# Transformer block with mLSTM, neighbourhood attention, memory attention and MLP

A Trainium2 kernel in Tile, and a series of changes to it. Each change is traced through the code, then its result is given.

Phase 1 runs `block_a` over four blocks of 512 tokens: TensorE projects the input with hi/lo split operands (`mm3`), ScalarE and VectorE evacuate PSUM, and results go to DRAM scratch (`self.scr`). Phase 2 runs the mLSTM chunks together with the remaining gate projections, and phase 3 runs the gates left over, mixes the branches and runs the MLP. Small jobs and generator streams (query/key norms, memory attention, row statistics) are interleaved by `tick()`, which the matmul groups call between `k` steps and which pops one entry of `self.jobs` each time. PE instructions keep code order under `manual_schedule`; Tile orders the rest mainly through tile dependencies and the slots of each tag, such as two "ev" slots in phases 1 and 2.

## The inputs

The reference program's inputs, by name, type and shape:

~~~text
x: float32 [1, 2048, 1024]
mem: float32 [1, 256, 1024]
g_mix: float32 [1, 1024]
w_in: float32 [1, 1024, 5648]
conv_w: float32 [1, 5, 512]
conv_b: float32 [1, 512]
b_igate: float32 [1, 2, 4]
b_fgate: float32 [1, 2, 4]
g_mlstm: float32 [1, 512]
w_proj_mlstm: float32 [1, 512, 1024]
g_na_q: float32 [1, 32]
g_na_k: float32 [1, 32]
rpb: float32 [1, 8, 15, 31]
w_proj_na: float32 [1, 256, 1024]
g_mem: float32 [1, 1024]
w_mem_kv: float32 [1, 1024, 512]
g_mem_q: float32 [1, 64]
g_mem_k: float32 [1, 64]
w_proj_mem: float32 [1, 256, 1024]
w_out: float32 [1, 1024, 1024]
g_ffn: float32 [1, 1024]
w_up: float32 [1, 1024, 4096]
w_down: float32 [1, 4096, 1024]
~~~

## The kernel

This version passes the check below. Parts that the changes do not touch are left out, as marked.

~~~python
import contextlib
import functools
import numpy as np
import concourse.bass as bass
from concourse import mybir
F32 = mybir.dt.float32
F32R = mybir.dt.float32r
BF16 = mybir.dt.bfloat16
AF = mybir.ActivationFunctionType
ALU = mybir.AluOpType
AX = mybir.AxisListType
PSUM = bass.MemoryType.PSUM
DRAM = bass.MemoryType.DRAM
D = 1024
S = 2048
TB = 512
LOW, LATER, LATER_A, SOON = 100, 60, 60, 40
START_2, ROWS_2 = 20, 8
ALONE = 6
CUT = 384
PAD = 256
EV = {1: 2, 2: 2, 3: 8}
XT = 2
PREP_V = 2
RMS_0, MEM_LOAD = 2, 2
NA_LATER, NA_VALUES = 5, 3
NAB = 4
LATER_3 = 4
STORE = 'sync'
WSP, WRAW, AHEAD = 5, 3, 5
NB = S // TB
SCRATCH = 1024
EPS = 1e-6
NEG = -1e30
FF = 4096
ROWS, GW = 32, 64
GATES_1, GATES_2 = [2, 3], [1, 0]
SPILL = [0, 1]
NA_RATE = {0: 1, 1: 1, 2: 1, 3: 2}
def units(g):
    def navm(w):
        return [(np.concatenate([w[q:q + 256, 2064:2576], w[q:q + 256, 1536:1552]], axis=1)
                 .reshape(2, 128, 528).transpose(1, 0, 2), 2) for q in range(0, 1024, 256)]
    def ch(w):
        return [(w[:, c:c + 128].reshape(8, 128, 128).transpose(1, 0, 2), 8) for c in range(0, w.shape[1], 128)]
    def tok(w):
        return [(w[q:q + 256, c:c + 512].reshape(2, 128, 512).transpose(1, 0, 2), 2)
                for c in range(0, w.shape[1], 512) for q in range(0, w.shape[0], 256)]
    win = g["w_in"]
    return dict(w_mem_kv=tok(g["w_mem_kv"]), naqk=tok(win[:, 1552:2064]), qk=ch(win[:, 0:512]),
                v=tok(win[:, 512:1024]),
                gate=ch(win[:, 2576:5648]), o=tok(win[:, 1024:1536]),
                proj=ch(np.concatenate([g["w_proj_mlstm"], g["w_proj_na"], g["w_proj_mem"]])),
                w_out=ch(g["w_out"]), up=ch(g["w_up"]), down=tok(g["w_down"]), navm=navm(win))
# ... lines 55 to 62 left out
class Body:
    def __init__(self, tc, a):
        self.tc, self.nc, self.a = tc, tc.nc, a
        self.n = 0
        self.later, self.ahead = LATER, AHEAD
        self.streams, self.qkq, self.memq, self.aux_end = [], [], [], False
        self.na_ready, self.na_end, self.na_rate, self.tk = [], False, 1, 0
        self.na_v, self.na_vfree, self.scored = [], 2, False
        self.jobs, self.out, self.split = [], (), ()
        self.wplan, self.wready = self.plan(), []
    def t(self, tag, shape, bufs, dt=F32):
        self.n += 1
        return self.p_a.tile(list(shape), dt, name=f"{tag}_{self.n}", tag=tag, bufs=bufs)
    def ev(self):
        return self.t("ev", [128, 512], self.ev_bufs)
    def store(self, dst, src):
        getattr(self.nc, STORE).dma_start(dst, src)
    def ps(self, tag, shape=(128, 512)):
        self.n += 1
        return self.p_ps.tile(list(shape), F32, name=f"{tag}_{self.n}", tag=tag, padded_shape=[128, 512] if len(shape) == 2 else None)
    def tick(self):
        f = self.jobs.pop(0) if self.jobs else None
        if f:
            f()
        with self.queued(self.out):
            for g in list(self.streams):
                try:
                    next(g)
                except StopIteration:
                    self.streams.remove(g)
        self.tk = (self.tk + 1) % 4
    def drain(self):
        while self.streams:
            self.tick()
    def unit_stream(self, q, lanes):
        live = [None] * len(lanes)
        while q or any(live) or not self.aux_end:
            for i, ticks in enumerate(lanes):
                if self.tk not in ticks:
                    continue
                while live[i] or q:
                    live[i] = live[i] or q.pop(0)
                    try:
                        next(live[i])
                        break
                    except StopIteration:
                        live[i] = None
            yield
    def plan(self):
        u = unit_index()
        self.down = u["down"]
        out = []
        for b in range(NB):
            for n in ("naqk", "qk") + ("w_mem_kv",) * (b == 0) + ("navm", "v"):
                out += u[n]
            if b in GATES_1:
                out += u["gate"]
            out += u["o"]
        out += u["gate"] + u["gate"][:ALONE]
        up = [(u["up"][j][0], u["up"][j + 1][0], "sums") for j in range(0, FF // 128, 2)]
        return out + (u["proj"] + u["w_out"] + up) * (NB // 2)
    def fetch(self, parts=1):
        nc = self.nc
        entry = self.wplan.pop(0)
        if len(entry) == 3:
            self.wready.append(self.fetch_sums(*entry[:2]))
            return
        i, nk = entry
        self.n += 1
        raw = self.p_w.tile([128, 1056], F32, name=f"wr_{self.n}", tag="wraw", bufs=WRAW)
        w = self.p_ws.tile([128, 2112], F32R, name=f"ws_{self.n}", tag="wsp", bufs=WSP)
# ... lines 134 to 151 left out
    def fetch_sums(self, i0, i1):
        nc = self.nc
        raw, ops = [], {}
        for i in (i0, i1):
            self.n += 1
            r = self.p_w.tile([128, 1056], F32, name=f"wr_{self.n}", tag="wraw", bufs=WRAW)[:, :1024]
# ... lines 158 to 160 left out
        for names in (("a11", "s2"), ("s1", "s3"), ("a12", "a22"), ("s4",)):
            self.n += 1
            w = self.p_ws.tile([128, 2112], F32R, name=f"ws_{self.n}", tag="wsp", bufs=WSP)
# ... lines 164 to 184 left out
    def take(self, n=4):
        size = lambda: sum(4 if isinstance(w, dict) else 1 for w in self.wready)
        while (len(self.wready) < n or size() < n + self.ahead) and self.wplan:
            self.fetch()
        w, self.wready = self.wready[:n], self.wready[n:]
        return w
    def mm3(self, out, lhs, rhs, first, last, more=False):
        mm = self.nc.tensor.matmul
        if more:
            mm = functools.partial(mm, skip_group_check=True)
        mm(out, lhs[0], rhs[0], start=first, stop=False)
        mm(out, lhs[0], rhs[1], start=False, stop=False)
        mm(out, lhs[1], rhs[0], start=False, stop=last)
    def run(self):
        tc = self.tc
        with tc.tile_pool(name="ws", bufs=1) as self.p_ws, \
             tc.tile_pool(name="h", bufs=1) as self.p_h, \
             tc.tile_pool(name="w", bufs=1) as self.p_w, \
             tc.tile_pool(name="c", bufs=1) as self.p_c, \
             tc.tile_pool(name="dr", bufs=1, space=DRAM) as self.p_d:
            self.pad(self.p_ws, 128)
            with tc.manual_schedule(engines={mybir.EngineType.PE}):
                self.phases()
    def pad(self, pool, n):
        self.n += 1
        self.nc.vector.memset(pool.tile([128, n // 4], F32, name=f"pad_{self.n}"), 0.0)
    def psum(self, fn, **bufs):
        with self.tc.tile_pool(name="ps" + fn.__name__, bufs=1, space=PSUM) as pool:
            self.p_ps = PsPool(pool, bufs)
            fn()
    def phases(self):
# ... lines 216 to 218 left out
        with tc.tile_pool(name="x", bufs=1) as self.p_x, \
             tc.tile_pool(name="p1", bufs=1) as self.p_a:
            self.ev_bufs = EV[1]
            self.psum(self.phase_1, mm=2, tr=3, mx=3)
        with tc.tile_pool(name="b", bufs=1) as self.p_b:
            self.pad(self.p_b, PAD)
            with tc.tile_pool(name="p2", bufs=1) as self.p_a:
                self.ev_bufs = EV[2]
                self.psum(self.phase_2, mm=2, pn=2, mx=4)
            with tc.tile_pool(name="p3", bufs=1) as self.p_a:
                self.ev_bufs = EV[3]
                self.psum(self.phase_3, mm=8)
    def consts(self):
        nc, a = self.nc, self.a
        ct = lambda name, shape, dt=F32: self.p_c.tile(shape, dt, name=name)
        self.ident = ct("ident", [128, 128])
        nc.vector.memset(self.ident, 0.0)
        nc.gpsimd.affine_select(out=self.ident, in_=self.ident, compare_op=ALU.not_equal, fill=1.0,
                                base=0, pattern=[[-1, 128]], channel_multiplier=1)
        self.ones = ct("ones", [128, 128])
        nc.vector.memset(self.ones, 1.0)
        self.mhalf = ct("mhalf", [128, 16])
        nc.vector.memset(self.mhalf, -0.5)
        self.gbc = ct("gbc", [128, D])
    def scratch(self):
        d = lambda name, shape, dt=F32: self.p_d.tile(shape, dt, name=name)
        self.scr = dict(
            qk=d("s_qk", [128, 4, S]),
            v=[d(f"s_v{b}", [TB, 512]) for b in range(NB)],
            og=[d(f"s_o{b}", [TB, 512]) for b in range(NB)],
            gate=[d(f"s_g{b}", [24, 128, TB]) for b in range(NB)],
            rb=d("s_rb", [128, TB]),
            qs=d("s_qs", [128, 8, 2, 2, 2, 128]),
            ks=d("s_ks", [128, 2, 2, S]),
            vna=d("s_vna", [2, ROWS, 40, 256]),
            hf=[d(f"s_hf{c}", [128, 512]) for c in range(S // 128)],
            sk=[d(f"s_sk{c}", [128, 6, 128]) for c in range(S // 128)],
            hna=d("s_hna", [128, 2, 2, S]),
            hmem=d("s_hmem", [128, 2, 2, S]),
            ig=d("s_ig", [8, S]),
            fg=d("s_fg", [8, S]),
            lf=d("s_lf", [8, S]),
            w=[[d(f"s_w{i}{b}", [4, TB]) for b in range(NB)] for i in range(2)],
            r=[[d(f"s_r{i}{b}", [4, 4, 128]) for b in range(NB)] for i in range(2)],
            hm=[d(f"s_hm{b}", [128, 8, TB]) for b in range(NB)],
            hT={b: d(f"s_hT{b}", [128, 2, 8, TB]) for b in SPILL},
            x2=[d(f"s_x2{b}", [8, 128, TB]) for b in range(NB)],
            a=[[d(f"s_a{i}{q}", [128, 3, 2, TB]) for q in range(FF // 512)] for i in range(NB // 2)],
            s=[[d(f"s_s{i}{q}", [128, 4, 2, TB]) for q in range(FF // 512)] for i in range(NB // 2)],
            t=[d(f"s_t{q}", [128, 2, 2, 2, 512]) for q in range(FF // 512)],
        )
    def rstd(self, ss, n, tag, factor=1.0):
# ... lines 271 to 273 left out
        r = self.sm_pool(tag).tile([128, k], F32, name=f"rs_{self.n}", tag="rs" + tag, bufs=4)
# ... lines 275 to 277 left out
    def small(self, k, tag):
        self.n += 1
        return self.sm_pool(tag).tile([128, k], F32, name=f"sm_{self.n}", tag=f"sm{tag}{k}", bufs=9 if k < 16 else 6)
    def sm_pool(self, tag):
        return self.p_a if tag == "l" else self.p_c
    def phase_1(self):
        nc, a = self.nc, self.a
        p_a = self.p_a
        nc.scalar.activation(p_a.tile([128, 16], F32, name="warm"), self.mhalf, AF.Exp)
        self.xorder = [(b, t) for b in range(1, NB) for t in range(4)]
        self.xhs = []
        self.hT = self.p_h.tile([128, 2, 8, TB], F32R, name="hT", tag="hT", bufs=1)
        self.streams = [self.unit_stream(self.qkq, [(1, 3)]), self.unit_stream(self.memq, [(3,), (3,)]), self.na_stream()]
        w = self.first_loads()
        self.bif = p_a.tile([16, 1], F32, name="bif")
        nc.sync.dma_start(self.bif, a["b_if"])
        cw = p_a.tile([128, 4, 6], F32, name="cw")
        nc.sync.dma_start(cw, a["conv_wb"])
        self.cw = p_a.tile([128, 4, 6], F32, name="cws")
        nc.vector.tensor_scalar(self.cw[:, 0:2], cw[:, 0:2], 1.0 / 16, None, ALU.mult)
        nc.vector.tensor_scalar(self.cw[:, 2:4], cw[:, 2:4], 0.5, None, ALU.mult)
        self.nsb = [p_a.tile([128, 480], F32, name=f"nsb{i}") for i in range(3)]
        for x in self.nsb:
            nc.vector.memset(x, 0.0)
        self.halo = p_a.tile([128, 4, 4], F32, name="halo")
        nc.vector.memset(self.halo, 0.0)
        gna = p_a.tile([128, 2], F32, name="gna_raw")
        nc.sync.dma_start(gna, a["g_na"])
        self.gna = p_a.tile([128, 2], F32, name="gna")
# ... lines 307 to 314 left out
    def prep_x(self):
        if self.xorder:
# ... lines 317 to 320 left out
            for k in range(8):
                nc.vector.scalar_tensor_tensor(xt[:, k], xt[:, k], self.gmix[:, k:k + 1], rb, ALU.mult, ALU.mult)
            self.xhs.append((xt, t))
    def trans_x(self, later=1):
        if self.xhs:
            xh, t = self.xhs.pop(0)
            self.jobs += [None] * (later - len(self.jobs) - 1)
            for g in range(2):
                self.jobs.append(lambda g=g: self.split_part(xh[:, 4 * g:4 * g + 4], self.hT, t, g))
    def split_part(self, p, dst, t, g):
        nc = self.nc
        hi = dst[:, 0, 4 * g:4 * g + 4, t * 128:(t + 1) * 128]
        lo = dst[:, 1, 4 * g:4 * g + 4, t * 128:(t + 1) * 128]
        nc.scalar.activation(hi, p, AF.Copy)
        nc.vector.tensor_tensor(lo, p, hi.bitcast(F32), ALU.subtract)
    def rms_x(self, b):
        nc = self.nc
        ss = self.small(4, "x")
        load = lambda t: self.x_tile(self.a["x"][b * TB + t * 128:b * TB + t * 128 + 128])
        xs = [load(0)]
        yield
        xs.append(load(1))
        for t in range(4):
            yield
            xt = xs[t]
            nc.scalar.activation(xt, xt, AF.Square, accum_out=ss[:, t:t + 1])
            if t < 2:
                xs.append(load(t + 2))
        yield
        r = self.rstd(ss, D, "x")
        yield
        self.rb = self.gbc[:, b % 2 * TB:(b % 2 + 1) * TB]
        dg = self.t("zna", [128, 512], 4).rearrange("p (t c) -> p t c", t=4)
        nc.vector.tensor_tensor(dg, self.ident.unsqueeze(1).to_broadcast([128, 4, 128]),
                                r.unsqueeze(2).to_broadcast([128, 4, 128]), ALU.mult)
        for _ in range(4):
            yield
        p = self.ps("tr")
        nc.tensor.matmul(p, self.ones, dg.rearrange("p t c -> p (t c)"), start=True, stop=True)
        nc.scalar.activation(self.rb, p, AF.Copy)
    def x_tile(self, src):
        self.n += 1
        xt = self.p_x.tile([128, D], F32, name=f"xt_{self.n}", tag="xt", bufs=XT)
        self.nc.sync.dma_start(xt, src)
        return xt
    def lhs_tok(self, hT, k, t):
        sl = slice(t * 128, (t + 1) * 128)
        return hT[:, 0, k, sl], hT[:, 1, k, sl]
    def tok_group(self, lhsT, w, t, cols=slice(0, 512), every=2):
        p = self.ps("mm")[:, :cols.stop - cols.start]
        for k in range(8):
            wk = w[k // 2]
            self.mm3(p, self.lhs_tok(lhsT, k, t), (wk[:, 0, k % 2, cols], wk[:, 1, k % 2, cols]), k == 0, k == 7)
            if k % every == every - 1:
                self.tick()
        return p
    def ch_group(self, w, rhs, cuts=(0, TB)):
        p = self.ps("mm")
        for c0, c1 in zip(cuts, cuts[1:]):
            for k in range(8):
                self.mm3(p[:, c0:c1], (w[:, 0, k], w[:, 1, k]), (rhs[:, 0, k, c0:c1], rhs[:, 1, k, c0:c1]), k == 0, k == 7)
                if k % 2 and c0 == 0:
                    self.tick()
        return p
    def block_a(self, b):
        nc, a = self.nc, self.a
        hT = self.hT
        rt = lambda t: self.r0[:, t:t + 1] if b == 0 else 1.0
        w = self.take(4) if b else ()
        for t in range(4) if b else ():
# ... lines 391 to 393 left out
            z = self.t("zna", [128, 512], 4)
            self.out = nc.scalar.activation(z, p, AF.Copy).ins,
            self.qkq.append(self.na_qk(b, t, z.rearrange("p (a b) -> p a b", b=32)))
        if b == 0:
            mem = self.mem_load()
            self.jobs += [lambda: next(mem, None)] * 16
        if b + 1 < NB:
            rms = self.rms_x(b + 1)
            self.jobs += [lambda: next(rms, None), None] * 8 + [lambda: next(rms, None)] * 5
        if b in SPILL:
            for k in range(8):
                self.jobs += [lambda k=k: self.store(self.scr["hT"][b][:, :, k], hT[:, :, k].bitcast(F32)), None]
        for c in range(4):
            self.conv(b, c, self.ch_group(self.take(1)[0], hT))
        if b == 0:
            self.mem_kv()
        w = self.take(4)
        zif = self.t("zif", [128, 4, 16], 1)
        for t in range(4):
            p = self.tok_group(hT, w, t, slice(0, 256), 4)
            s = self.ev()[:, 0:256]
            self.out = nc.scalar.activation(s, p, AF.Copy, scale=rt(t)).ins,
            for half in range(2):
                for r in range(2):
                    p0 = r * 64 + half * 24
                    self.store(self.scr["vna"][half, 8 * b + 2 * t + r], s[p0:p0 + 40])
            p = self.tok_group(hT, w, t, slice(256, 528), 4)
            z = self.t("zm", [128, 256], 4)
            v = nc.vector.tensor_scalar(z, p[:, 0:256], rt(t), None, ALU.mult) if b == 0 else nc.vector.tensor_copy(z, p[:, 0:256])
            self.out = v.ins, nc.scalar.activation(zif[:, t], p[:, 256:272], AF.Copy, scale=rt(t)).ins
            self.memq.append(self.mem_unit(b, t, z))
        for g in {0: [0], 1: [1, 2], 2: [3, 4], 3: [5, 6, 7]}[b]:
            self.na_ready.append(g)
        self.jobs += [None, None, lambda: self.if_rows(b, zif)]
        w, sums = self.take(4), None
        for t in range(4):
            if t == PREP_V and b + 1 < NB and b not in GATES_1:
                self.prep_x()
            p = self.tok_group(hT, w, t)
            s = self.ev()
            self.out = nc.scalar.activation(s, p, AF.Copy, scale=rt(t)).ins,
            self.store(self.scr["v"][b][t * 128:(t + 1) * 128], s)
            if b == NB - 1 and t % 2 == 0:
                sums = sums or self.sums_down(15)
                sums = next(sums, None) and sums
        if b in GATES_1:
            sums, qs = None, list(range(7)) if b + 1 < NB else list(range(7, 15))
            for j in range(24):
                if j == 22 and b + 1 < NB:
                    self.prep_x()
                self.gate(b, j)
                if j < 21 or b + 1 == NB:
                    if j % 3 != 2:
                        sums = sums or self.sums_down(qs.pop(0))
                        sums = next(sums, None) and sums
        gml = self.gbc[:, b % 2 * TB:(b % 2 + 1) * TB]
        nc.sync.dma_start(gml, a["g_mlstm"])
        w = self.take(4)
        for t in range(4):
# ... lines 453 to 457 left out
            s = self.ev()
            self.out = nc.scalar.activation(s, p, AF.Tanh, scale=0.5 if b else self.r0[:, 4 + t:5 + t]).ins,
            nc.vector.scalar_tensor_tensor(s, s, 1.0, gml, ALU.add, ALU.mult)
            self.store(self.scr["og"][b][t * 128:(t + 1) * 128], s)
            if b == NB - 1:
                ts = slice(t * 128, (t + 1) * 128)
# ... lines 464 to 470 left out
    def sums_down(self, q):
        nc = self.nc
        r = [self.x_tile(self.a["w_units"][self.down[half * FF // 256 + q][0]]) for half in range(2)]
        yield True
        prio = self.tc.cur_priority
        self.tc.cur_priority = prio + LOW
# ... lines 477 to 479 left out
        for half in range(2):
            self.store(self.scr["t"][q // 2][:, half, :, q % 2], r[half].rearrange("p (n c) -> p n c", n=2))
        self.tc.cur_priority -= LOW
    def if_rows(self, b, zif):
        nc = self.nc
        p = self.ps("tr", (128, 4, 128))
        for t in range(4):
            nc.tensor.transpose(p[0:16, t], zif[:, t], self.ident)
        s = self.ev()
        nc.scalar.activation(s[0:16], p[0:16].rearrange("p a b -> p (a b)"), AF.Identity, bias=self.bif)
        for j, name in enumerate(("ig", "fg")):
            self.store(self.scr[name][:, b * TB:(b + 1) * TB], s[8 * j:8 * j + 8])
    def gate(self, b, j, w=None, hT=None, cuts=(0, TB)):
        p = self.ch_group(w or self.take(1)[0], hT or self.hT, cuts)
        s = self.ev()
        if b == 0:
            self.out = self.nc.vector.tensor_tensor(s, p, self.rb, ALU.mult).ins,
            self.nc.scalar.activation(s, s, AF.Tanh, scale=0.5)
        else:
            self.out = self.nc.scalar.activation(s, p, AF.Tanh, scale=0.5).ins,
        self.store(self.scr["gate"][b][j], s)
    def late_gates(self, more):
        while self.gq and more():
            i, j, new, cuts = self.gq.pop(0)
            if new:
                self.gw, = self.take(1)
            self.gate(GATES_2[i], j, self.gw, self.h2[i], cuts)
    def phase_2(self):
        nc, a = self.nc, self.a
        hB = self.p_b.tile([128, 2, 8, TB], F32R, name="hB", tag="B", bufs=1)
        load = lambda k: nc.sync.dma_start(hB[:, :, k].bitcast(F32), self.scr["hT"][GATES_2[1]][:, :, k])
        self.jobs += [None] * 4
        for k in range(8):
            self.jobs += [lambda k=k: load(k), None]
        self.rb = self.gbc[:, 0:TB]
        nc.sync.dma_start(self.rb, self.scr["rb"])
# ... lines 516 to 519 left out
        whole = (0, TB)
        self.gq = [(0, j, True, whole) for j in range(ALONE)]
        self.gq[0] = (0, 0, True, (0, CUT, TB))
        for j in range(ALONE, 24):
            self.gq += [(0, j, True, whole), (1, j, False, whole)]
        self.gq += [(1, j, True, whole) for j in range(ALONE)]
        self.late_gates(lambda: self.streams)
        self.drain()
    def ml_stream(self):
        rows = self.ml_rows(0)
        for tick in range(START_2):
            if tick >= ROWS_2:
                next(rows, None)
            yield
        slot = 0
        dirs = [list(range(16)), list(range(15, -1, -1))]
        live = [[], []]
        when = {0: [3, 2], 1: [1], 2: [], 3: [3, 1, 2, 1, 2, 3, 1, 0]}
        d = 0
        while any(dirs) or any(live[0]) or any(live[1]):
            c = dirs[d].pop(0) if dirs[d] else None
            if slot % 8 == 3 and slot < 24:
                rows = self.ml_rows(slot // 8 + 1)
            slot += 1
            live[d] = [None if c is None else self.ml_chunk(d, c)] + live[d][:3]
            for tick in range(4):
                for age in when[tick]:
                    if age < len(live[d]) and live[d][age]:
                        next(live[d][age], None)
                if tick < 3:
                    next(rows, None)
                yield
            if len(live[d]) == 4:
                live[d][3] = None
            d = 1 - d
    def conv(self, b, c, p):
        nc = self.nc
        last = b == NB - 1
        n = TB + 2 if last else TB
        self.n += 1
        z = self.p_a.tile([128, TB + 6], F32, name=f"cz_{self.n}", tag="cz", bufs=3)
# ... lines 561 to 571 left out
        y = self.p_a.tile([128, TB + 2], F32, name=f"cy_{self.n}", tag="cy", bufs=2)[:, :n]
# ... lines 573 to 575 left out
        th = self.p_a.tile([128, TB + 2], F32, name=f"ct_{self.n}", tag="cy", bufs=2)[:, :n]
# ... lines 577 to 582 left out
    def ml_consts(self):
        nc, p = self.nc, self.p_a
        t = lambda name, shape, dt=F32: p.tile(shape, dt, name=name)
# ... lines 586 to 596 left out
    def row(self, tag, shape, bufs=2):
        self.n += 1
        return self.p_a.tile(list(shape), F32, name=f"{tag}_{self.n}", tag=tag, bufs=bufs)
    def quarters(self):
        x = self.ev()
        return [x[:, i * 128:i * 128 + 128] for i in range(4)]
# ... lines 603 to 617 left out
    def ml_rows(self, n):
        nc = self.nc
        ig, lf, bs, m, w = self.pack
        cm, a, r = m[:, 1:TB + 1], ig, bs
        dirs = [(d, n if d == 0 else 3 - n, slice(32 * d, 32 * d + 4)) for d in range(2)]
        rev = lambda d, x: x[:, ::-1] if d else x
        for d, b, hs in dirs:
            for x, name in ((lf, "lf"), (ig, "ig")):
                nc.sync.dma_start(x[hs], self.scr[name][4 * d:4 * d + 4, b * TB:(b + 1) * TB])
        for _ in range(4):
            yield
        for d, _, hs in dirs:
            nc.vector.tensor_tensor_scan(rev(d, bs[hs]), self.reset[hs], rev(d, lf[hs]), 0.0, ALU.mult, ALU.add)
            yield
        for d, _, hs in dirs:
            ce = m[hs, 0:1] if d == 0 else m[hs, TB + 1:TB + 2]
            carry = self.carry[hs]
            nc.vector.tensor_copy(ce, carry)
            nc.vector.tensor_tensor_scan(rev(d, cm[hs]), rev(d, lf[hs]), rev(d, ig[hs]), ce, ALU.add, ALU.max)
            nc.vector.tensor_copy(carry, m[hs, TB:TB + 1] if d == 0 else m[hs, 1:2])
            yield
        nc.vector.tensor_tensor(a, ig, bs, ALU.subtract)
        nc.vector.tensor_tensor(r, bs, cm, ALU.subtract)
        for d, b, hs in dirs:
            self.store(self.scr["r"][d][b].rearrange("c h t -> h c t"), r[hs].rearrange("h (c t) -> h c t", t=128))
        yield
        for d, _, hs in dirs:
            ms = (m[hs, 0:TB] if d == 0 else m[hs, 2:TB + 2]).rearrange("p (c t) -> p c t", t=128)
            ms = ms[:, :, 0:1] if d == 0 else ms[:, :, 127:128]
            nc.vector.tensor_tensor(w[hs].rearrange("p (c t) -> p c t", t=128), r[hs].rearrange("p (c t) -> p c t", t=128),
                                    ms.to_broadcast([4, 4, 128]), ALU.add)
        nc.scalar.activation(w, w, AF.Exp)
        for d, b, hs in dirs:
            self.store(self.scr["w"][d][b], w[hs])
        for d, b, hs in dirs:
            yield
            p = self.ps("mx", (128, 4, 128))
            for c in range(4):
                for x, col in ((cm, 0), (a, 4)):
                    nc.tensor.transpose(p[:, c, col:col + 4], x[hs, c * 128:(c + 1) * 128], self.ident[hs, hs])
            em, ac = self.row(f"r_em{d}", (128, 4, 4)), self.row(f"r_a{d}", (128, 4, 4))
            nc.scalar.activation(em, p[:, :, 0:4], AF.Exp, scale=-1.0)
            nc.vector.tensor_copy(ac, p[:, :, 4:8])
            self.rows[d, b] = dict(em=em, ac=ac)
# ... lines 662 to 667 left out
    def behind(self):
        return self.queued(self.marks)
    def ml_chunk(self, d, c):
# ... lines 671 to 676 left out
        R = self.rows[d, b]
# ... lines 678 to 742 left out
        C = self.state[d]
# ... lines 744 to 802 left out
    def na_qk(self, b, t, z):
        nc = self.nc
        sq = self.t("sq", [128, 16, 32], 1)
        r0 = self.r0[:, t:t + 1] if b == 0 else 1.0
        nc.scalar.activation(sq, z, AF.Square, scale=r0)
        ss = self.small(16, "q")
        nc.vector.tensor_reduce(ss, sq, AX.X, ALU.add)
        r = self.rstd(ss, 32, "q")
        if b == 0:
            nc.gpsimd.tensor_scalar(r, r, r0, None, ALU.mult)
        yield
        yield
        yield
        nc.gpsimd.tensor_tensor(z, z, r.unsqueeze(2).to_broadcast([128, 16, 32]), ALU.mult)
        yield
        yield
        pt = self.ps("tr", (128, 4, 128))
        zf = z.rearrange("p a b -> p (a b)")
        for i in range(4):
            nc.tensor.transpose(pt[:, i], zf[:, i * 128:(i + 1) * 128], self.ident)
        if t % 2 == 0:
            self.stq = self.t("stq", [128, 2, 2, 2, 128], 1, F32R)
        rows = slice(t % 2 * 64, t % 2 * 64 + 64)
        g = self.gna[:, 0:1]
        for hg in range(2):
            pv = pt[:, hg].rearrange("p (r f c) -> p f r c", r=2, f=2)
            hi, lo = (self.stq[:, hg, l, :, rows].rearrange("p f (r c) -> p f r c", r=2) for l in range(2))
            nc.scalar.activation(hi, pv, AF.Copy, scale=g)
            for f in range(2):
                nc.vector.scalar_tensor_tensor(lo[:, f], pv[:, f], g, hi[:, f].bitcast(F32), ALU.mult, ALU.subtract)
        if t % 2 == 1:
            fl = lambda x: x.rearrange("p a b c d -> p (a b c d)")
            self.store(fl(self.scr["qs"][:, 2 * b + t // 2]), fl(self.stq).bitcast(F32))
        stk = self.t("stk", [128, 2, 2, 128], 1, F32R)
        g = self.gna[:, 1:2]
        nc.scalar.activation(stk[:, :, 0], pt[:, 2:4], AF.Copy, scale=g)
        nc.vector.scalar_tensor_tensor(stk[:, :, 1], pt[:, 2:4], g, stk[:, :, 0].bitcast(F32), ALU.mult, ALU.subtract)
        t0 = b * TB + t * 128
        self.store(self.scr["ks"][:, :, :, t0:t0 + 128].rearrange("p a b t -> p (a b) t"),
                   stk.rearrange("p a b t -> p (a b) t").bitcast(F32))
# ... lines 843 to 893 left out
    def na_load_qk(self, g, hg, kr0, nr):
        nc = self.nc
        q = self.p_a.tile([96, 4, 256], F32R, name=f"naq{g}_{hg}", tag="naq", bufs=2)
        k = self.p_a.tile([96, 4, 11 * 64], F32R, name=f"nak{g}_{hg}", tag="nak", bufs=2)
# ... lines 898 to 916 left out
    def na_load_v(self):
# ... lines 918 to 924 left out
        vt = self.p_a.tile([120, 4, 128], F32, name=f"nav{g}_{hg}_{half}", tag="nav", bufs=2)
# ... lines 926 to 930 left out
    def na_bias(self, u, h):
        bias = self.p_a.tile([128, 440], F32, name=f"nab{u['g']}_{u['hg']}_{u['half']}_{h}", tag="nab", bufs=NAB)
# ... lines 933 to 983 left out
    def first_loads(self):
# ... lines 985 to 988 left out
        self.gmix = p_a.tile([128, 8], F32, name="gmix")
        nc.scalar.dma_start(self.gmix, a["gT_mix"])
        xs = [p_a.tile([128, 4 * 704], F32, name=f"xs{i}", tag="nak", bufs=2)[:, :2 * D].rearrange("p (t c) -> p t c", t=2) for i in range(2)]
# ... lines 992 to 1012 left out
        for t in range(4):
            self.n += 1
            x = self.x_tile(a["x"][t * 128:t * 128 + 128]) if t < 2 else p_a.tile([128, D], F32, name=f"xr{t}", tag="naq", bufs=2)
            if t > 1:
                nc.sync.dma_start(x, a["x"][t * 128:t * 128 + 128])
            self.xr.append(x)
        for k in range(8):
            split(1, k)
        w = self.take(4)
        gq = p_a.tile([128, 2], F32, name="gmqk_raw")
        nc.sync.dma_start(gq, a["g_mem_qk"])
        self.gmqk = p_a.tile([128, 2], F32, name="gmqk")
        nc.vector.tensor_scalar(self.gmqk[:, 0:1], gq[:, 0:1], 0.125, None, ALU.mult)
        nc.vector.tensor_copy(self.gmqk[:, 1:2], gq[:, 1:2])
        self.gmem = p_a.tile([128, 8], F32, name="gmem")
        nc.sync.dma_start(self.gmem, a["g_mem"])
        self.mk = p_a.tile([128, 2, 2, 256], F32R, name="mk")
        self.mv = p_a.tile([128, 2, 256], F32, name="mv")
        self.r0 = p_a.tile([128, 8], F32, name="r0")
        return w
    def first_rms(self):
        nc = self.nc
        ss = self.small(4, "x")
        for t, x in enumerate(self.xr):
            nc.scalar.activation(x, x, AF.Square, accum_out=ss[:, t:t + 1])
            yield
        r = self.rstd(ss, D, "x")
        nc.gpsimd.tensor_copy(self.r0[:, 0:4], r)
        nc.gpsimd.tensor_scalar(self.r0[:, 4:8], r, 0.5, None, ALU.mult)
        yield
        self.rb0 = self.gbc[:, 0:TB]
        dg = self.ev().rearrange("p (t c) -> p t c", t=4)
        nc.vector.tensor_tensor(dg, self.ident.unsqueeze(1).to_broadcast([128, 4, 128]),
                                r.unsqueeze(2).to_broadcast([128, 4, 128]), ALU.mult)
        for _ in range(7):
            yield
        p = self.ps("tr")
        nc.tensor.matmul(p, self.ones, dg.rearrange("p t c -> p (t c)"), start=True, stop=True)
        nc.scalar.activation(self.rb0, p, AF.Copy)
        self.store(self.scr["rb"], self.rb0)
    def first_tiles(self, w):
        nc, hT = self.nc, self.hT
        rms = self.first_rms()
        self.jobs += [None] * RMS_0 + [lambda: next(rms, None)] * 13
        zs = [self.t("zna", [128, 512], 4) for _ in range(4)]
        unit = lambda t: self.qkq.append(self.na_qk(0, t, zs[t].rearrange("p (a b) -> p a b", b=32)))
        ps = [self.ps("mx") for _ in range(2)]
        for k in range(8):
            wk = w[k // 2]
            for t in range(2):
                self.mm3(ps[t], self.lhs_tok(hT, k, t), (wk[:, 0, k % 2], wk[:, 1, k % 2]), k == 0, k == 7)
            self.tick()
        self.out = tuple(nc.scalar.activation(z, p, AF.Copy).ins for z, p in zip(zs, ps))
        for t in (2, 3):
            p = self.tok_group(hT, w, t)
            self.out = nc.scalar.activation(zs[t], p, AF.Copy).ins,
            unit(t - 2)
        unit(2)
        unit(3)
    def mem_load(self):
        nc, a, p_a = self.nc, self.a, self.p_a
        raw = [p_a.tile([128, D], F32, name=f"memT{i}", tag="naq", bufs=2) for i in range(2)]
# ... lines 1075 to 1078 left out
        self.memT = [p_a.tile([128, 4 * 704], F32R, name=f"memh{i}", tag="nak", bufs=2)[:, :2 * D].rearrange("p (k t) -> p k t", k=8)
# ... lines 1080 to 1082 left out
        for k in range(8):
            x, g = raw[k // 4][:, k % 4 * 256:k % 4 * 256 + 256], self.gmem[:, k:k + 1]
            hi, lo = (m[:, k] for m in self.memT)
            nc.scalar.activation(hi, x, AF.Copy, scale=g)
            nc.vector.scalar_tensor_tensor(lo, x, g, hi.bitcast(F32), ALU.mult, ALU.subtract)
            yield
# ... lines 1089 to 1092 left out
    def mem_kv(self):
        nc = self.nc
        w = self.take(4)
        ps = [self.ps("mx") for _ in range(2)]
        for k in range(8):
            wk = w[k // 2]
            for t in range(2):
                ts = slice(t * 128, (t + 1) * 128)
                self.mm3(ps[t], tuple(m[:, k, ts] for m in self.memT), (wk[:, 0, k % 2], wk[:, 1, k % 2]), k == 0, k == 7)
            self.tick()
        out = []
        for t, p in enumerate(ps):
            z = self.t("zm", [128, 256], 4)
            out.append(nc.scalar.activation(z, p[:, 0:256], AF.Copy).ins)
            out.append(nc.vector.tensor_copy(self.mv[:, t], p[:, 256:512]).ins)
            self.memq.append(self.mem_keys(t, z, self.rm[:, t:t + 1]))
        self.out = tuple(out)
    def mem_keys(self, t, z, rm):
        nc = self.nc
        nc.vector.tensor_scalar(z, z, rm, None, ALU.mult)
        nc.vector.tensor_scalar(self.mv[:, t], self.mv[:, t], rm, None, ALU.mult)
        yield from self.mem_norm(z)
        yield
        yield
        self.mem_trans(z, self.mk[:, :, :, t * 128:(t + 1) * 128], self.gmqk[:, 1:2])
    def mem_norm(self, z):
# ... lines 1119 to 1126 left out
        nc.gpsimd.tensor_tensor(z4, z4, r.unsqueeze(2).to_broadcast([128, 4, 64]), ALU.mult)
    def mem_trans(self, z, dst, g):
        nc = self.nc
        pt = self.ps("tr", (128, 4, 128))[:, 0:2]
        for p in range(2):
            nc.tensor.transpose(pt[:, p], z[:, p * 128:(p + 1) * 128], self.ident)
        nc.scalar.activation(dst[:, 0], pt, AF.Copy, scale=g)
        nc.vector.scalar_tensor_tensor(dst[:, 1], pt, g, dst[:, 0].bitcast(F32), ALU.mult, ALU.subtract)
    def mem_unit(self, b, t, z):
        nc = self.nc
        yield from self.mem_norm(z)
        yield
        q = self.t("mq", [128, 2, 2, 128], 2, F32R)
        self.mem_trans(z, q, self.gmqk[:, 0:1])
        yield
        es = []
        self.scored = True
        psc = [self.ps("mx", (128, 2, 256)) for _ in range(2)]
        for p in range(2):
            for i, (lq, lk) in enumerate(((0, 0), (0, 1), (1, 0))):
                for j in range(2):
                    js = slice(j * 64, j * 64 + 64)
                    nc.tensor.matmul(psc[j][:, p], q[js, lq, p], self.mk[js, lk, p], start=i == 0, stop=i == 2)
        nms, sms = ([self.small(2, "m") for _ in range(2)] for _ in range(2))
        for nm, pj in zip(nms, psc):
            nc.vector.tensor_reduce(nm, pj, AX.X, ALU.max, negate=True)
        for nm, sm, pj in zip(nms, sms, psc):
            e = self.t("me", [128, 2, 256], 4)
            for p in range(2):
                nc.scalar.activation(e[:, p], pj[:, p], AF.Exp, bias=nm[:, p:p + 1], accum_out=sm[:, p:p + 1])
            es.append(e)
        for e, sm in zip(es, sms):
            rs = self.small(2, "m")
            nc.vector.reciprocal(rs, sm)
            nc.vector.tensor_tensor(e, e, rs.unsqueeze(2).to_broadcast([128, 2, 256]), ALU.mult)
        yield
        yield
        ptp = []
        for e in es:
            tp = self.ps("tr", (128, 4, 128))
            for p in range(2):
                for kt in range(2):
                    nc.tensor.transpose(tp[:, 2 * p + kt], e[:, p, kt * 128:(kt + 1) * 128], self.ident)
            pT = self.t("mpT", [128, 4, 128], 4)
            nc.scalar.activation(pT, tp, AF.Copy)
            ptp.append(pT)
            yield
        po = self.ps("mx", (128, 4, 128))
        for p in range(2):
            for kt in range(2):
                for j in range(2):
                    h = 2 * p + j
                    nc.tensor.matmul(po[j * 64:(j + 1) * 64, p], self.mv[:, kt, h * 64:(h + 1) * 64], ptp[j][:, 2 * p + kt],
                                     start=kt == 0, stop=kt == 1, tile_position=(0, j * 64))
        ho = self.t("mho", [128, 2, 2, 128], 1, F32R)
        nc.scalar.activation(ho[:, 0], po[:, 0:2], AF.Copy)
        nc.vector.tensor_tensor(ho[:, 1], po[:, 0:2], ho[:, 0].bitcast(F32), ALU.subtract)
        t0 = b * TB + t * 128
        self.store(self.scr["hmem"][:, :, :, t0:t0 + 128], ho.bitcast(F32))
    def phase_3(self):
        nc, a = self.nc, self.a
        X = self.p_a.tile([128, 5, 2, 4, TB], F32R, name="X")
        self.X = {x: X[:, i] for i, x in enumerate(("b11", "t2", "t1", "t3", "b22"))}
        planes = lambda x: self.X[x].rearrange("p l k t -> p (l k) t")
        mix = [[planes("b11"), planes("t2")], [planes("t3"), planes("b22")]]
        self.gffn = self.p_a.tile([128, 8], F32, name="gffn")
        order = list(reversed(range(NB)))
        for j in range(2):
            self.load_mix(order[j], mix[j])
        nc.sync.dma_start(self.gffn, a["gT_ffn"])
        self.late_gates(lambda: True)
        B = self.p_b.tile([128, 2, 2, 4, TB], F32R, name="B", tag="B", bufs=1)
        self.X.update(b21=B[:, 0], t4=B[:, 1])
        for i in range(0, NB, 2):
            pair = order[i:i + 2]
            if i:
                self.hT = self.p_h.tile([128, 2, 8, TB], F32R, name="yT", tag="hT", bufs=1)
            yT = [[planes("b21"), planes("t4")], [self.hT[:, l] for l in range(2)]]
# ... lines 1205 to 1214 left out
    def load_mix(self, b, mix):
        ts = slice(b * TB, (b + 1) * TB)
        for k in range(0, 8, 2):
            for l in range(2):
                if k < 4:
                    src = self.scr["hm"][b][:, 4 * l + k:4 * l + k + 2]
                else:
                    src = self.scr["hna" if k < 6 else "hmem"][:, l, :, ts]
                self.nc.sync.dma_start(mix[l][:, k:k + 2].bitcast(F32), src)
# ... lines 1224 to 1279 left out
    def operands(self, x, half, j, k, kept):
# ... lines 1281 to 1284 left out
        stt = nc.vector.scalar_tensor_tensor
        def split(n, src, scale=None):
            if scale is None:
                nc.scalar.activation(part(n, 0), src, AF.Copy)
                nc.vector.tensor_tensor(part(n, 1), src, f32(n, 0), ALU.subtract)
            else:
                nc.scalar.activation(part(n, 0), src, AF.Copy, scale=scale)
                stt(part(n, 1), src, scale, f32(n, 0), ALU.mult, ALU.subtract)
        def less(src, n, scale=None):
            e = self.ev()
            if scale is None:
# ... lines 1296 to 1315 left out
    def up_tiles(self, i):
        u = self.p_h.tile([128, 8192], F32, name=f"u{i}", tag="hT", bufs=1)
# ... lines 1318 to 1361 left out
    def mlp_down(self, i, pair, then):
        nc = self.nc
        S, T, B = (lambda n: ("s", n)), (lambda h, n: ("t", h, n)), (lambda h, n: ("b", h, n))
# ... lines 1365 to 1367 left out
        acc = self.p_h.tile([128, 4, 4, 512], F32, name=f"acc{i}", tag="hT", bufs=1)
# ... lines 1369 to 1374 left out
        def fetch():
# ... lines 1376 to 1384 left out
            else:
                self.n += 1
                raws[1] = self.p_w.tile([128, 1056], F32, name=f"wr_{self.n}", tag="wraw", bufs=WRAW)[:, :1024].rearrange("p (u c) -> p u c", u=2)
# ... lines 1388 to 1443 left out
class PsPool:
    def __init__(self, pool, bufs):
        self.pool, self.bufs = pool, bufs
    def tile(self, shape, dt, name, tag, padded_shape=None):
        n = int(np.prod(shape[1:]))
        if tag not in self.bufs:
            tag = "mx"
        t = self.pool.tile([128, 512], dt, name=name, tag=tag, bufs=self.bufs[tag])
        t = t[:, :n]
        if len(shape) == 3:
            t = t.rearrange("p (a b) -> p a b", b=shape[2])
        return t
# ... lines 1456 to 1472 left out
def layout(inp):
# ... lines 1474 to 1481 left out
    return dict(
# ... lines 1483 to 1486 left out
        g_na=np.stack([np.tile(g["g_na_q"], 4), np.tile(g["g_na_k"], 4)], axis=1),
        g_mem_qk=np.stack([np.tile(g["g_mem_q"], 2), np.tile(g["g_mem_k"], 2)], axis=1),
        rpb=_rpb_layout(g["rpb"]))
def kernel(**inputs):
# ... lines 1491 to 1495 left out
    for k, v in layout({k: np.asarray(v) for k, v in inputs.items()}).items():
        v = np.ascontiguousarray(v)
        arrays[f"in_{k}_dram"] = v
        a[k] = nc.dram_tensor(f"in_{k}_dram", v.shape, mybir.dt.from_np(v.dtype), kind="ExternalInput").ap()
    a["out"] = nc.dram_tensor("out_0_dram", (D, S), F32, kind="ExternalOutput").ap()
# ... lines 1501 to 1505 left out
~~~

## The check

Each version is built for the chip and then run in the instruction-level simulator with its race detector on. The run must end, and the outputs must be finite and agree with the reference within bounds. A version can fail by a data race (a PSUM bank conflict among them), a semaphore race, a deadlock, NaN or inf, wrong values, a read of memory that it has not written, or a refusal by the build. The simulator fills memory that was never written with NaN and refuses most reads of bytes that still belong to an earlier tile. Tile gives a tile its slot at its first write; tiles of one tag take their slots in the order in which the code first writes them, while other ready work may be reordered; a deadlock over slots is found when the kernel is built.

## Change 1, to the kernel above

~~~diff
--- before.py
+++ after.py
@@ -353,7 +353,7 @@
         dg = self.t("zna", [128, 512], 4).rearrange("p (t c) -> p t c", t=4)
         nc.vector.tensor_tensor(dg, self.ident.unsqueeze(1).to_broadcast([128, 4, 128]),
                                 r.unsqueeze(2).to_broadcast([128, 4, 128]), ALU.mult)
-        for _ in range(4):
+        for _ in range(7):
             yield
         p = self.ps("tr")
         nc.tensor.matmul(p, self.ones, dg.rearrange("p t c -> p (t c)"), start=True, stop=True)
~~~

The change makes `rms_x` yield seven times instead of four between the multiply that fills `dg` and the `self.ones` matmul on it. Two things are to be checked: whether the `next(rms, None)` jobs queued in `block_a` carry `rms_x` through its last write of `self.rb` before `prep_x` reads it, and whether `dg` keeps its "zna" slot until that matmul has read it.

`block_a` queues `[lambda: next(rms, None), None] * 8 + [lambda: next(rms, None)] * 5`, which is 13 calls. `rms_x` yields once after `load(0)`, four times in its `t` loop, once before `rstd`, once after it, and now seven times after `dg`: 14 yields. The matmul and `nc.scalar.activation(self.rb, p, AF.Copy)` therefore belong to call 15, and call 13 stops at the sixth of the seven yields.

`dg` takes one of four "zna" slots. The matmul that would read it is never emitted, so no reader holds that slot and nothing is lost there.

Call 8 has already set `self.rb` to `gbc[:, 512:1024]` for block 1. `consts` allocates `gbc` without a memset, and block 0 uses columns 0:512 for `rb0` and `gml`. Block 0 reaches `t == PREP_V` after 16 + 8 + 16 + 8 = 48 ticks, past the 16 + 21 = 37 queued entries. There `prep_x` multiplies `xt[:, k]` by `rb`, reading the half of `gbc` that was never written.

Verdict: it reads memory that it has not written, or goes out of bounds.

Result: the version read memory that it had not written, or went out of bounds.

~~~text
RuntimeError: Attempt to read data for sbuf tensor gbc_82 (id: 10) accessed memory that's uninitialized
~~~

## Change 2, to the kernel above

~~~diff
--- before.py
+++ after.py
@@ -18,7 +18,7 @@
 START_2, ROWS_2 = 20, 8
 ALONE = 6
 CUT = 384
-PAD = 256
+PAD, PAD_C = 256, 288
 EV = {1: 2, 2: 2, 3: 8}
 XT = 2
 PREP_V = 2
@@ -68,6 +68,7 @@
         self.streams, self.qkq, self.memq, self.aux_end = [], [], [], False
         self.na_ready, self.na_end, self.na_rate, self.tk = [], False, 1, 0
         self.na_v, self.na_vfree, self.scored = [], 2, False
+        self.ticks, self.mem_at, self.held = 0, -1, []
         self.jobs, self.out, self.split = [], (), ()
         self.wplan, self.wready = self.plan(), []
     def t(self, tag, shape, bufs, dt=F32):
@@ -77,6 +78,12 @@
         return self.t("ev", [128, 512], self.ev_bufs)
     def store(self, dst, src):
         getattr(self.nc, STORE).dma_start(dst, src)
+    def stores(self):
+        for dst, src in self.held:
+            ins = getattr(self.nc, STORE).dma_start(dst, src).ins
+            self.tc.add_manual_dep(ins, self.last.name, mybir.DependencyInfo(
+                mybir.DependencyClass.NoSync, mybir.DependencyReason.DATA), reason="stores")
+        self.held = []
     def ps(self, tag, shape=(128, 512)):
         self.n += 1
         return self.p_ps.tile(list(shape), F32, name=f"{tag}_{self.n}", tag=tag, padded_shape=[128, 512] if len(shape) == 2 else None)
@@ -91,6 +98,7 @@
                 except StopIteration:
                     self.streams.remove(g)
         self.tk = (self.tk + 1) % 4
+        self.ticks += 1
     def drain(self):
         while self.streams:
             self.tick()
@@ -194,7 +202,7 @@
             mm = functools.partial(mm, skip_group_check=True)
         mm(out, lhs[0], rhs[0], start=first, stop=False)
         mm(out, lhs[0], rhs[1], start=False, stop=False)
-        mm(out, lhs[1], rhs[0], start=False, stop=last)
+        self.last = mm(out, lhs[1], rhs[0], start=False, stop=last).ins
     def run(self):
         tc = self.tc
         with tc.tile_pool(name="ws", bufs=1) as self.p_ws, \
@@ -240,6 +248,7 @@
         self.mhalf = ct("mhalf", [128, 16])
         nc.vector.memset(self.mhalf, -0.5)
         self.gbc = ct("gbc", [128, D])
+        self.pad(self.p_c, PAD_C)
     def scratch(self):
         d = lambda name, shape, dt=F32: self.p_d.tile(shape, dt, name=name)
         self.scr = dict(
@@ -380,6 +389,8 @@
             for k in range(8):
                 self.mm3(p[:, c0:c1], (w[:, 0, k], w[:, 1, k]), (rhs[:, 0, k, c0:c1], rhs[:, 1, k, c0:c1]), k == 0, k == 7)
                 if k % 2 and c0 == 0:
+                    if k == 3:
+                        self.stores()
                     self.tick()
         return p
     def block_a(self, b):
@@ -408,7 +419,7 @@
         if b == 0:
             self.mem_kv()
         w = self.take(4)
-        zif = self.t("zif", [128, 4, 16], 1)
+        zif = []
         for t in range(4):
             p = self.tok_group(hT, w, t, slice(0, 256), 4)
             s = self.ev()[:, 0:256]
@@ -418,10 +429,10 @@
                     p0 = r * 64 + half * 24
                     self.store(self.scr["vna"][half, 8 * b + 2 * t + r], s[p0:p0 + 40])
             p = self.tok_group(hT, w, t, slice(256, 528), 4)
-            z = self.t("zm", [128, 256], 4)
-            v = nc.vector.tensor_scalar(z, p[:, 0:256], rt(t), None, ALU.mult) if b == 0 else nc.vector.tensor_copy(z, p[:, 0:256])
-            self.out = v.ins, nc.scalar.activation(zif[:, t], p[:, 256:272], AF.Copy, scale=rt(t)).ins
-            self.memq.append(self.mem_unit(b, t, z))
+            z = self.t("zm", [128, 272], 4)
+            self.out = nc.scalar.activation(z, p, AF.Copy, scale=rt(t)).ins,
+            zif.append(z[:, 256:272])
+            self.memq.append(self.mem_unit(b, t, z[:, 0:256]))
         for g in {0: [0], 1: [1, 2], 2: [3, 4], 3: [5, 6, 7]}[b]:
             self.na_ready.append(g)
         self.jobs += [None, None, lambda: self.if_rows(b, zif)]
@@ -484,7 +495,7 @@
         nc = self.nc
         p = self.ps("tr", (128, 4, 128))
         for t in range(4):
-            nc.tensor.transpose(p[0:16, t], zif[:, t], self.ident)
+            nc.tensor.transpose(p[0:16, t], zif[t], self.ident)
         s = self.ev()
         nc.scalar.activation(s[0:16], p[0:16].rearrange("p a b -> p (a b)"), AF.Identity, bias=self.bif)
         for j, name in enumerate(("ig", "fg")):
@@ -497,7 +508,7 @@
             self.nc.scalar.activation(s, s, AF.Tanh, scale=0.5)
         else:
             self.out = self.nc.scalar.activation(s, p, AF.Tanh, scale=0.5).ins,
-        self.store(self.scr["gate"][b][j], s)
+        self.held.append((self.scr["gate"][b][j], s))
     def late_gates(self, more):
         while self.gq and more():
             i, j, new, cuts = self.gq.pop(0)
@@ -1102,7 +1113,7 @@
             self.tick()
         out = []
         for t, p in enumerate(ps):
-            z = self.t("zm", [128, 256], 4)
+            z = self.t("zm", [128, 272], 4)[:, 0:256]
             out.append(nc.scalar.activation(z, p[:, 0:256], AF.Copy).ins)
             out.append(nc.vector.tensor_copy(self.mv[:, t], p[:, 256:512]).ins)
             self.memq.append(self.mem_keys(t, z, self.rm[:, t:t + 1]))
@@ -1139,8 +1150,10 @@
         q = self.t("mq", [128, 2, 2, 128], 2, F32R)
         self.mem_trans(z, q, self.gmqk[:, 0:1])
         yield
+        while self.mem_at == self.ticks:
+            yield
         es = []
-        self.scored = True
+        self.scored, self.mem_at = True, self.ticks
         psc = [self.ps("mx", (128, 2, 256)) for _ in range(2)]
         for p in range(2):
             for i, (lq, lk) in enumerate(((0, 0), (0, 1), (1, 0))):
~~~

The change defers gate stores through `self.held` to a later `ch_group`, moves `zif` into widened "zm" tiles, spaces `mem_unit` scoring by tick and pads `p_c`. Two things are to be checked: whether columns 256:272 of each "zm" tile stay intact until `if_rows` transposes them, and whether every pair in `self.held` is stored before its "ev" slot is needed again or its pool closes.

One activation, `nc.scalar.activation(z, p, AF.Copy, scale=rt(t))`, writes all 272 columns of each "zm" tile of `block_a`. `mem_unit` is handed `z[:, 0:256]` and `if_rows` transposes `z[:, 256:272]`. The ranges are disjoint, and the slot is released only after both readers, so the gate columns stay intact.

`gate` calls `ch_group` first, and the diff's one `self.stores()` call sits there, at `k == 3`. The gate's own pair is appended afterwards by `self.held.append(...)`, so each pair waits for the next `ch_group`. `self.gq` ends with `(1, j, True, whole)` for j = 0 to 5, and `GATES_2[1]` is 0, so the last gate is `gate(0, 5)`.

Once `late_gates(lambda: True)` has emptied `self.gq`, the printed lines that call `ch_group`, the `conv` line of `block_a` and `gate`, are all behind. The pair for `scr["gate"][0][5]` remains in `self.held`. That store was the writer of this [128, 512] plane, so the plane keeps the simulator's NaN fill, and block 0's gating takes it as input.

Verdict: it produces NaN or inf.

Result: the version produced NaN or inf.

~~~text
NonfiniteError: s_g0_94 has 65536 nan elements, 100%
~~~

## Change 3, to the kernel above

~~~diff
--- before.py
+++ after.py
@@ -1044,7 +1044,7 @@
         dg = self.ev().rearrange("p (t c) -> p t c", t=4)
         nc.vector.tensor_tensor(dg, self.ident.unsqueeze(1).to_broadcast([128, 4, 128]),
                                 r.unsqueeze(2).to_broadcast([128, 4, 128]), ALU.mult)
-        for _ in range(7):
+        for _ in range(4):
             yield
         p = self.ps("tr")
         nc.tensor.matmul(p, self.ones, dg.rearrange("p t c -> p (t c)"), start=True, stop=True)
@@ -1053,7 +1053,7 @@
     def first_tiles(self, w):
         nc, hT = self.nc, self.hT
         rms = self.first_rms()
-        self.jobs += [None] * RMS_0 + [lambda: next(rms, None)] * 13
+        self.jobs += [None] * RMS_0 + [lambda: next(rms, None)] * 10
         zs = [self.t("zna", [128, 512], 4) for _ in range(4)]
         unit = lambda t: self.qkq.append(self.na_qk(0, t, zs[t].rearrange("p (a b) -> p a b", b=32)))
         ps = [self.ps("mx") for _ in range(2)]
~~~

The change shortens the wait in `first_rms` before its matmul from seven yields to four and queues ten `next(rms, None)` jobs instead of thirteen. Two things are to be checked: whether ten calls carry `first_rms` through its write of `self.rb0` and the store to `scr["rb"]`, and whether the matmul, now three ticks earlier, and the jobs queued behind the calls find their inputs written and their slots obtainable.

`first_rms` yields four times in its `Square` loop, once after writing `self.r0`, and now four times after `dg`: nine yields. Call 10 runs the matmul, `nc.scalar.activation(self.rb0, p, AF.Copy)` and `self.store(self.scr["rb"], self.rb0)`. The queue holds exactly `[lambda: next(rms, None)] * 10`, so the generator reaches its end.

Those entries stand behind `[None] * RMS_0`, two of them: 12 in all, so call 10 falls on tick 12. `first_tiles` ticks 8 times in its paired loop and 4 times in each of two `tok_group` calls, 16 in all. Twelve entries, like fifteen, drain inside it, so the memory and `rms_x` jobs of `block_a(0)` still start on an empty queue.

On tick 12 `unit(0)` has not yet been appended, so no `na_qk` competes for the three "tr" slots. `dg` was filled on call 6 from `self.ident` and `r`, and Tile makes the matmul wait for it. `self.r0` is written on call 5, ahead of every `na_qk`. Inputs and slots are there.

Verdict: it passes the check.

Result: the version passed the check.
